# A change to a kernel

A Trainium2 kernel in raw Bass. Each change is traced through the code before it is run; then its result is given, and at the end why.

## The inputs

From the reference program:

~~~python
D_MODEL = 1024
BATCH = 1
SEQ = 512
DEPTH = 1
DEC_BATCH = 8
DEC_SEQ = 4
PAST_LEN = 1024
PAGE_SIZE = 128
D_MIX = D_MODEL
D_A = D_MIX // 4
G_A = 4
GD_A = D_A // G_A
CHUNK = 128
HEAD_DIM = 64
H_B = (D_MIX - D_A) // HEAD_DIM
D_B = H_B * HEAD_DIM
D_IN = 2 * D_A + 3 * D_B
DILATED = ((128, 1), (512, 4), (2048, 16))
WIN_MAX = max(w for w, _ in DILATED)
QBLK = 128
ROT_DIM = HEAD_DIM // 4
ROPE_THETA = 500000.0
PEER_HEADS = 8
N_KEYS = 128
N_EXPERTS = N_KEYS * N_KEYS
D_KEY = 256
DK_HALF = D_KEY // 2
TOPK = 16
TOK_BLK = 256
EPS = 1e-6
NEG = -1e30
kernel_name = "hybrid_gmlp_dilated_peer_step"
_drawn_inputs = setup_inputs
def setup_inputs(seed: int = 0) -> dict:
    key = jax.random.key(seed)
    ks = jax.random.split(key, 20)
    buf = min(WIN_MAX, PAST_LEN)
    f32 = jnp.float32
    nrm = lambda k, shape, sc: jax.random.normal(k, shape, f32) * sc
    return {
        "x_prompt": nrm(ks[0], (BATCH, SEQ, D_MODEL), 1.0),
        "x_sample": nrm(ks[1], (DEC_BATCH, DEC_SEQ, D_MODEL), 1.0),
        "cache_k_win": nrm(ks[2], (DEPTH, DEC_BATCH, buf, H_B, HEAD_DIM), 1.0),
        "cache_v_win": nrm(ks[3], (DEPTH, DEC_BATCH, buf, H_B, HEAD_DIM), 1.0),
        "attn_norm": 1.0 + nrm(ks[4], (DEPTH, D_MODEL), 0.02),
        "w_in": nrm(ks[5], (DEPTH, D_MODEL, D_IN), D_MODEL ** -0.5),
        "ln_v_g": 1.0 + nrm(ks[6], (DEPTH, D_A), 0.02),
        "ln_v_b": nrm(ks[7], (DEPTH, D_A), 0.02),
        "w_s": nrm(ks[8], (DEPTH, G_A, CHUNK, CHUNK), CHUNK ** -0.5),
        "b_s": 1.0 + nrm(ks[9], (DEPTH, G_A, CHUNK), 0.1),
        "w_out": nrm(ks[10], (DEPTH, D_MIX, D_MODEL), D_MIX ** -0.5),
        "ffn_norm": 1.0 + nrm(ks[11], (DEPTH, D_MODEL), 0.02),
        "peer_w_q": nrm(ks[12], (DEPTH, D_MODEL, PEER_HEADS * D_KEY), D_MODEL ** -0.5),
        "peer_sub_keys": nrm(ks[13], (DEPTH, PEER_HEADS, 2, N_KEYS, DK_HALF), DK_HALF ** -0.5),
        "peer_u": nrm(ks[14], (DEPTH, N_EXPERTS, D_MODEL), D_MODEL ** -0.5),
        "peer_v": nrm(ks[15], (DEPTH, N_EXPERTS, D_MODEL), 0.25),
        "final_norm": 1.0 + nrm(ks[16], (D_MODEL,), 0.02),
    }
def setup_inputs(seed=0):
    import zlib
    import numpy as np
    out = dict(_drawn_inputs(seed))
    spreads = {}
    factors = {'attn_norm': 2.829,
     'ln_v_g': 19.484,
     'ln_v_b': 20.205,
     'ffn_norm': 9.695,
     'final_norm': 23.367}
    for name, (base, spread) in spreads.items():
        noise = np.random.default_rng([zlib.crc32(name.encode()), seed]).standard_normal(out[name].shape)
        drawn = base * np.exp(spread * noise) if base else spread * noise
        out[name] = __import__('jax').numpy.asarray(drawn.astype(out[name].dtype))
    for name, factor in factors.items():
        out[name] = (out[name] * factor).astype(out[name].dtype)
    return out
~~~

## The kernel

This version passes the check below. Parts that the changes do not touch are left out, as marked.

~~~python
import math
from contextlib import ExitStack
import numpy as np
import concourse.bass as bass
from concourse import mybir
from concourse.alu_op_type import AluOpType as ALU
ACT = mybir.ActivationFunctionType
AX = mybir.AxisListType
F32 = mybir.dt.float32
U32 = mybir.dt.uint32
P = 128
D = 1024
# ... lines 13 to 18 left out
GA = 4
PAIRS = NH // 2
TOK = SEQ + NSAMP
TILES = [(t * P, P) for t in range(SEQ // P)] + [(SEQ, NSAMP)]
NT = len(TILES)
SAMP = NT - 1
HALF = DB // 2
CHUNKS = [("uv", 0, 2 * DA)] + [(n, 2 * DA + i * DB + j * HALF, HALF)
                                for i, n in enumerate("qkv") for j in range(2)]
BRANCHES = ((128, 1), (512, 4), (2048, 16))
NEG = -1e30
EPS = 1e-6
STRIDED = 128
NEAR = 512
CK = STRIDED + NEAR
NEWK = NSAMP
SROWS = NH * NS
SCOLS = CK + NEWK
CG, NCG = 32, 3
OUT_COLS = ((0, 192), (192, 384), (384, 512))
GROWS = SROWS // NCG
HEADS = 8
NKEYS = 128
TOPK = 16
SLOTS = HEADS * TOPK
UR, VR = 6, 6
RING = 3
GROUPS = P // NSAMP
LINKS = 12
STEPS = [HEADS] * (NT - 1) + [HEADS // GROUPS]
# ... lines 49 to 64 stand in the diff
    ctx = ExitStack()
    with ctx:
        def sb(name, n, dt=F32):
            return ctx.enter_context(nc.sbuf_tensor(name, [P, n], dt))
        def sem(name):
            return ctx.enter_context(nc.semaphore(name))
        area_w = sb("area_w", 16384)
        area_r = sb("area_r", 14720)
        area_t = sb("area_t", KD * TOK)
        area_x = sb("area_x", NT * D)
        area_v = sb("area_v", 6400)
        area_c = sb("area_c", 3328)
        def cut(area, a, *dims):
            n = math.prod(dims)
            v = area[:, a:a + n]
            if len(dims) == 2:
                v = v.rearrange("p (a b) -> p a b", a=dims[0])
            if len(dims) == 3:
                v = v.rearrange("p (a b c) -> p a b c", a=dims[0], b=dims[1])
            return v
        PIECE = KD * 512
        w_ring = [cut(area_w, s * PIECE, KD, 512) for s in range(RING)]
        w_o_half = [cut(area_w, (1 + i) * PIECE, KD // 2, D) for i in range(2)]
        WQ = KD * 2 * P
        wq_first = [cut(area_w, (((h // 2) % RING) * 2 + h % 2) * WQ, KD, 2 * P) for h in range(HEADS)]
        kc = [cut(area_w, 2 * s * PIECE, PAIRS, CK) for s in range(2)]
        vc = cut(area_w, PIECE, CK // P, DB)
        w_o_cols = [cut(area_w, c * PIECE, KD, 512) for c in range(2)]
        wq_ring = [cut(area_w, 2 * PIECE + a, KD, 2 * P) for a in (0, WQ, 2 * WQ + D)]
        s_rest = cut(area_w, 0, NT - 1, HEADS, 2 * NKEYS)
        x_first = cut(area_w, RING * PIECE, D)
        s_first = cut(area_w, RING * PIECE + D, HEADS, 2 * NKEYS)
        s_early = cut(area_v, NT * D, EARLY, 2 * NKEYS)
        cand = cut(area_w, RING * PIECE + 3 * D, TOPK * TOPK)
        cand_left = cut(area_w, RING * PIECE + 3 * D + 256, TOPK * TOPK)
        hot = cut(area_w, RING * PIECE + 3 * D + 512, 2 * TOPK * TOPK).rearrange("p (c i j) -> p c i j", c=2, i=TOPK)
# ... lines 101 to 104 left out
        keys = cut(area_r, 2 * PAIRS * TOK + UR * D, 2 * HEADS * NKEYS)
# ... lines 106 to 143 left out
        eid_samp = cut(area_c, 3072, SLOTS)
        gate_samp = cut(area_c, 3200, SLOTS)
        gain = sb("gain", D)
        ident = sb("ident", P)
        iota = sb("iota", TOPK)
# ... lines 149 to 152 left out
        tops_all = sb("tops", SLOTS)
        tops = tops_all[:].rearrange("p (h k) -> p h k", h=HEADS)
        rt = sb("rt", 8 * TOPK)
        rtu = sb("rtu", 5 * TOPK, U32)
        eid = sb("eid", 2 * SLOTS, U32)
        eidx = sb("eidx", SLOTS)
        eidT = sb("eidT", 2 * SLOTS, U32)
        gate = sb("gate", SLOTS)
        gate_grp = sb("gate_grp", NSAMP)
        hid_two = sb("hid", 2 * SLOTS)
        hid = [hid_two[:, s * SLOTS:(s + 1) * SLOTS] for s in range(2)]
        val = [rt[:, c * TOPK:(c + 1) * TOPK] for c in range(2)]
        pick = [rt[:, (4 + c) * TOPK:(5 + c) * TOPK] for c in range(2)]
        top = rt[:, 6 * TOPK:7 * TOPK]
        den8 = rt[:, 7 * TOPK:7 * TOPK + 8]
        rden8 = rt[:, 7 * TOPK + 8:8 * TOPK]
        idx = [rtu[:, c * TOPK:(c + 1) * TOPK] for c in range(2)]
        both = rtu[:, 0:2 * TOPK], rt[:, 2 * TOPK:4 * TOPK]
        digits = rtu[:, 3 * TOPK:5 * TOPK].rearrange("p (c k) -> p c k", c=2)
        idfs = rt[:, 2 * TOPK:4 * TOPK].rearrange("p (c k) -> p c k", c=2)
        picks = rt[:, 4 * TOPK:6 * TOPK].rearrange("p (c k) -> p c k", c=2)
        pos = rtu[:, 2 * TOPK:3 * TOPK]
        digit = [rtu[:, (3 + c) * TOPK:(4 + c) * TOPK] for c in range(2)]
# ... lines 176 to 186 left out
        wq_in = [sem(f"wq_in{h}") for h in range(HEADS)]
# ... lines 188 to 216 left out
        route_link = sem("route_link")
        acc_read, y_squared, y_ready = sem("acc_read"), sem("y_squared"), sem("y_ready")
        block = ctx.enter_context(nc.Block())
        NC = len(CHUNKS)
        UNITS = [(c, 0) for c in range(NC)] + [(c, t) for c in range(NC) for t in range(1, NT)]
        QK = [(c, t) for c, t in UNITS if CHUNKS[c][0] in "qk"]
        qk_at = {u: i for i, u in enumerate(QK)}
        KS = [(c, t) for c, t in QK if CHUNKS[c][0] == "k"]
        k_at = {u: i for i, u in enumerate(KS)}
        NQ0 = 4
        MIX_AT = {0: 4} | {t: NC + 14 + 2 * (t - 1) for t in range(1, NT)}
        STATS_AT = {0: 0} | {t: NC + t - 1 for t in range(1, NT)}
        APPLY_AT = {t: STATS_AT[t] + (2 if t == 0 else 5) for t in range(NT)}
        def out_half(u):
            return half(u % 3) if u < NC else half((u - NC) % 2)
        def units_through(m):
            return m + 1 if m < NC else NC + (NT - 1) * (m - NC + 1)
        ATT, GROUP = [], []
# ... lines 235 to 237 left out
        NG0, NU0 = len(GROUP), len(ATT)
# ... lines 239 to 245 left out
                ATT.append(("s", i // 2))
        NG = len(GROUP)
        samp_at = {b: ATT.index(("s", b)) for b in range(NB)}
        samp_group = {b: GROUP.index([samp_at[b]]) for b in range(NB)}
        NORMED = [sum(ATT[i][0] != "s" for i in range(u + 1)) for u in range(len(ATT))]
        def grouped(t):
            return t == SAMP
        def span(u):
            return (P, (u[1] + 1) * P) if u[0] != "s" else (NCG * CG, SCOLS)
        def score_of(u):
            return score_first[u % SR] if u < NU0 else score[u % SR]
        def prob_of(u):
            return probT_first[u % 2] if u < NU0 else probT[u % 2]
        def score_psum(u, n):
            return half(u % 2)[:, 0:n] if ATT[u][0] != "s" else wide(0, n)
        U_OF = [SLOTS] * (NT - 1) + [SLOTS // GROUPS]
        U_END = [sum(U_OF[:t + 1]) for t in range(NT)]
        V_OF = [n for _, n in TILES]
        V_END = [sum(V_OF[:t + 1]) for t in range(NT)]
        NU, NV = U_END[-1], V_END[-1]
        def tile_of(i):
            return next(t for t in range(NT) if i < U_END[t])
        N_REST_U = len(UNITS) - NC
        N_ITER = NG - NG0 + 3
        def dots_by_unit(u):
            return DOTS_FIRST + (DOTS_PROJ - DOTS_FIRST) * (u - NC + 1) // N_REST_U
        def dots_in_group(i, j):
            if not NG0 <= i < NG:
                return 0
            sample = ATT[GROUP[i][0]][0] == "s"
# ... lines 276 to 282 stand in the diff
        score_at = {th: i for i, th in enumerate(SCORED)}
        EARLY_END = HEADS + EARLY
        def job_tokens(i):
            ts = JOBS[i][1]
            return TILES[ts[0]][0], sum(TILES[t][1] for t in ts)
        def scores_through(i):
            return sum(len(ts) for _, ts in JOBS[:i + 1])
        def s_of(t, h):
            n = TILES[t][1]
            if t == 0:
                return s_first[0:n, h, :]
            return s_early[0:n, h, :] if t == 1 and h < EARLY else s_rest[0:n, t - 1, h, :]
        def wait_apart(engine, what, value):
            engine.wait_ge(what, value)
            engine.sem_inc(passed, 1)
        N_FIRST, N_CONST = 7, 1 + 2 * NB + 1 + 2
        @block.sync
        def _(sp):
            def load_x(t):
                a, n = TILES[t]
                src = x_p[a:a + n, :] if t < SAMP else x_s
                sp.dma_start(x_tile[t][0:n, :], src).then_inc(x_in[t], 16)
            def load_w(m):
                s = m % RING
                _, a, n = CHUNKS[m % NC]
                sp.dma_start(w_ring[s][:, :, 0:n],
                             w_in[:, a:a + n].rearrange("(k p) n -> p k n", p=P)).then_inc(w_in_sem[s], 16)
            def load_w_o(i):
                k0 = i * (KD // 2) * P
# ... lines 312 to 329 left out
            for m in range(RING, NC):
# ... lines 331 to 346 left out
            for h in range(6, HEADS):
# ... lines 348 to 350 left out
            for m in range(NC, 2 * NC):
                if m < NC + RING:
                    sp.wait_ge(q_done[1], 4 + 2 * (m - NC))
# ... lines 354 to 370 left out
            for t, (a, n) in enumerate(TILES):
# ... lines 372 to 375 left out
            for b in range(NB):
# ... lines 377 to 381 left out
                else:
                    sp.wait_ge(route_link, HEADS * LINKS)
# ... lines 384 to 395 left out
            for i in range(HEADS + 3, len(JOBS)):
                sp.wait_ge(q_done[1], i - 2)
                load_wq(wq_ring[(i - HEADS) % 3], JOBS[i][0], wq_again[(i - HEADS) % 3])
            sp.wait_ge(xn_ready, NT)
            sp.dma_start(gain[:], gains[2:3, :].broadcast_to([P, D])).then_inc(gain_in, 16)
            for t, (a, n) in enumerate(TILES):
# ... lines 402 to 412 left out
        def _(pe):
# ... lines 414 to 446 left out
            def project(u):
# ... lines 448 to 450 left out
                m = c if u < NC else NC + c
                if t <= 1:
                    pe.wait_ge(w_in_sem[m % RING], 16 * (m // RING + 1))
                if u < NC:
# ... lines 455 to 458 left out
                elif u >= NC + 2:
# ... lines 460 to 505 left out
            def turn_probs(u):
# ... lines 507 to 513 left out
                for j, a in enumerate(range(0, n, P)):
# ... lines 515 to 569 left out
            def project_out(t, c, tokens=0):
# ... lines 571 to 577 left out
                        return w_o_half[k // (KD // 2)][:, k % (KD // 2), lo:hi]
                    return w_o_cols[c][:, k, lo - c * 512:hi - c * 512]
                for k in range(KD):
                    if t < SAMP:
                        mm = pe.matmul(ps[0:n, :], featT[:, k, a:a + n], w(k, c * 512, (c + 1) * 512),
                                       start=(k == 0), stop=(t == 0 and k == KD - 1))
                    else:
                        for g, (lo, hi) in enumerate(OUT_COLS):
                            pe.matmul(ps[CG * g:CG * g + n, 0:hi - lo], featT[:, k, a:a + n],
                                      w(k, c * 512 + lo, c * 512 + hi), start=(k == 0), stop=False)
                if t > 0:
                    pe.wait_ge(x_in[t], 32)
                    for g, (lo, hi) in enumerate(OUT_COLS if t == SAMP else ((0, 512),)):
                        mm = pe.matmul(ps[CG * g:CG * g + n, 0:hi - lo], ident[0:n, 0:n],
                                       x_tile[t][0:n, c * 512 + lo:c * 512 + hi], start=False, stop=True)
                mm.then_inc(out_done, 1)
                weigh_first(tokens)
            made = [0]
            def weigh_first(n):
                for j in range(made[0], made[0] + n):
                    weigh(0, j)
                made[0] += n
            def turn_xn(t):
                n = TILES[t][1]
                pe.wait_ge(xn_ready, t + 1)
                for i in range(2):
                    v = 2 * t + i
                    if v >= 2:
                        pe.wait_ge(xnT_ready, v - 1)
                    for k in range(4):
# ... lines 608 to 614 stand in the diff
                if i < HEADS:
                    pe.wait_ge(wq_in[h], 16)
                else:
                    pe.wait_ge(wq_again[(i - HEADS) % 3], 16 * ((i - HEADS) // 3 + 1))
                for c in range(2):
                    if i >= 1:
                        pe.wait_ge(q_copied[c], i)
                    for k in range(KD):
# ... lines 623 to 629 stand in the diff
                for c in range(2):
                    pe.wait_ge(q_copied[c], i + 1)
                for t in ts:
                    a, n = TILES[t]
                    k = score_at[t, h]
                    if k >= 2:
                        pe.wait_ge(s_ready, k - 1)
                    for c in range(2):
                        col = q_col_first[c] if i < HEADS else q_col_rest[c][:, a - first:a - first + n]
                        ps = half(6 + k % 2)[0:n, c * NKEYS:(c + 1) * NKEYS]
                        mm = pe.matmul(ps, col, keys[:, (2 * h + c) * NKEYS:(2 * h + c + 1) * NKEYS], start=True, stop=True)
                    mm.then_inc(s_done, 1)
            def turn_eid(t):
                pe.wait_ge(eidx_ready, HEADS * (t + 1))
                if t >= 1:
                    pe.wait_ge(eidT_ready, t)
                    pe.wait_ge(s_ready, HEADS * NT)
                turn(half(6)[:, 0:P], eidx[:], P).then_inc(eid_turned, 1)
            def turn_weights(t):
                pe.wait_ge(w_ready, t + 1)
                if t >= 1:
                    pe.wait_ge(wd_ready, t)
                turn(half(7)[:, 0:P], hid[t % 2], P).then_inc(w_turned, 1)
            def start_sum(t):
                n = TILES[t][1]
                if t >= 1:
                    pe.wait_ge(acc_read, t)
                for c in range(2):
                    if t < SAMP:
                        pe.matmul(acc[0:n, c, :], ident[0:n, 0:n], x_tile[t][0:n, c * 512:(c + 1) * 512],
# ... lines 660 to 678 left out
            for u in range(NC + 2):
                if u < NC:
# ... lines 681 to 687 left out
            pe.wait_ge(proj_read, NC)
            pe.wait_ge(gT_ready, 1)
            attend(0, NG0)
# ... lines 691 to 703 left out
            queries(0)
            key_scores(0)
            for h in range(1, HEADS + 1):
                if h < HEADS:
                    queries(h)
# ... lines 709 to 711 left out
            pe.wait_ge(s_ready, HEADS)
            for u in range(NC, len(UNITS) + 2):
                if u < len(UNITS):
                    project(u)
                if u - 2 >= NC and UNITS[u - 2] in qk_at:
# ... lines 717 to 721 left out
                turn_gated(t)
            pe.wait_ge(qkT_ready, len(QK))
            pe.wait_ge(gT_ready, NT)
            pe.wait_ge(proj_read, len(UNITS))
            attend(NG0, NG)
            pe.wait_ge(att_ready, len(ATT))
            turn_eid(0)
            pe.wait_ge(w_out_again[0], 16)
            project_out(1, 0)
            turn_weights(0)
            pe.wait_ge(eidT_ready, 1)
            start_sum(0)
            pe.wait_ge(w_out_again[1], 16)
            project_out(1, 1, 8)
            weigh_first(8)
            turn_xn(1)
            pe.wait_ge(xnT_ready, 4)
            pe.wait_ge(x2_ready, 4)
            for i in range(HEADS, EARLY_END):
                queries(i)
                weigh_first(4)
                key_scores(i)
            for c in range(2):
                pe.wait_ge(q_copied[c], EARLY_END)
            pe.wait_ge(s_ready, scores_through(EARLY_END - 1))
            for t in range(2, NT + 1):
                if t < NT:
                    project_out(t, 0, 4)
                    project_out(t, 1, 4)
                if t >= 3:
# ... lines 752 to 761 stand in the diff
            weigh_first(V_OF[0] - made[0])
            for t in range(1, NT):
                if t < SAMP:
                    turn_weights(t)
                start_sum(t)
                for j in range(V_OF[t]):
                    weigh(t, j)
                    if 1 <= t < SAMP - 1 and j == EID_AT:
                        turn_eid(t + 1)
        @block.scalar
        def _(act):
            def copy(out, src, scale=1.0):
                return nc.scalar.activation(out, src, ACT.Copy, scale=scale)
            ssq, rms = small[:, 0:8], small[:, 8:16]
            def root(t, what, k, done):
                n = TILES[t][1]
                act.wait_ge(what, k + 1)
                nc.scalar.activation(rms[0:n, t:t + 1], ssq[0:n, t:t + 1], ACT.Sqrt, scale=1.0 / D,
                                     bias=eps[0:n, :]).then_inc(done, 1)
            def square(t):
                n = TILES[t][1]
                act.wait_ge(x_in[t], 16)
                nc.scalar.activation(h_stage[t][0:n, :], x_tile[t][0:n, :], ACT.Square,
                                     accum_out=ssq[0:n, t:t + 1]).then_inc(summed, 1)
                root(t, summed, t, squared)
            def copy_turned(t):
                a, n = TILES[t]
                act.wait_ge(h_turned, t + 1)
                b = {0: 2, 1: 0, 2: 1, 3: 3, 4: 0}[t]
                for c in range(2):
# ... lines 792 to 865 left out
            def attend(lo, hi):
                def group(i):
                    return GROUP[i] if lo <= i < hi else []
                for i in range(lo, hi + 3):
# ... lines 870 to 884 left out
                    if i - NG0 == TOPS_ATT:
# ... lines 886 to 922 left out
            def copy_q(i):
                n = job_tokens(i)[1]
                for c in range(2):
# ... lines 926 to 928 left out
                    dst = q_col_first[c] if i < HEADS else q_col_rest[c][:, 0:n]
# ... lines 930 to 936 left out
            def read_out(t):
                n = TILES[t][1]
                for c in range(2):
                    act.wait_ge(out_done, 2 * t + c + 1)
                    for g, (lo, hi) in enumerate(OUT_COLS if t == SAMP else ((0, 512),)):
                        ins = copy(x_tile[t][0:n, c * 512 + lo:c * 512 + hi], half(4 + c)[CG * g:CG * g + n, 0:hi - lo])
                    ins.then_inc(x2_ready, 1)
            def exp_tops(t):
                n = TILES[t][1]
                act.wait_ge(route_link, (t + 1) * HEADS * LINKS)
# ... lines 947 to 981 left out
            for u in range(NC):
# ... lines 983 to 990 left out
            attend(0, NG0)
# ... lines 992 to 997 left out
            for h in range(HEADS):
                copy_q(h)
                copy_s(h)
            for u in range(NC, len(UNITS) + 2):
# ... lines 1002 to 1006 left out
                if u - 2 >= NC and UNITS[u - 2] in qk_at:
# ... lines 1008 to 1010 left out
            def clear(g):
                copy(wd[g].rearrange("p (a b) -> p a b", a=KD), ident[:].unsqueeze(1).to_broadcast([P, KD, P]), 0.0).then_inc(wz, 1)
# ... lines 1013 to 1019 left out
            attend(NG0, NG)
# ... lines 1021 to 1030 left out
            for i in range(HEADS, EARLY_END):
# ... lines 1032 to 1039 left out
            copy_q(EARLY_END)
            for i in range(EARLY_END, len(JOBS)):
# ... lines 1042 to 1056 left out
        def _(dve):
# ... lines 1058 to 1064 left out
            def scaled_norm(t, out, src):
                n = TILES[t][1]
                then(vec.reciprocal(rstd[0:n, t:t + 1], rms[0:n, t:t + 1]))
                return vec.scalar_tensor_tensor(out=out, in0=src, scalar=rstd[0:n, t:t + 1], in1=gain[0:n, :],
                                                op0=ALU.mult, op1=ALU.mult)
# ... lines 1070 to 1079 left out
            def ln_apply(t):
# ... lines 1081 to 1085 left out
                then(vec.tensor_scalar(v, v, st[:, 6:7], st[:, 7:8], ALU.subtract, ALU.mult))
                then(vec.tensor_tensor(v, v, lngb[0:n, 0, :], ALU.mult))
                vec.tensor_tensor(v, v, lngb[0:n, 1, :], ALU.add).then_inc(vn_ready, 1)
            def rotate(i, u):
# ... lines 1090 to 1097 left out
                vec.tensor_tensor(ab[:, 0], xr[:, :, 0:16],
                                  rope[0:n, 32 * t:32 * t + 16].unsqueeze(1).to_broadcast([n, nh, 16]), ALU.mult)
                vec.tensor_tensor(ab[:, 1, :, 0:8], xr[:, :, 8:16], cs[:, 2].to_broadcast([n, nh, 8]), ALU.mult)
                then(vec.tensor_tensor(ab[:, 1, :, 8:16], xr[:, :, 0:8], cs[:, 3].to_broadcast([n, nh, 8]), ALU.mult))
                vec.tensor_tensor(xr[:, :, 0:16], ab[:, 0], ab[:, 1], ALU.add).then_inc(roped, 1)
            def gate_u(t):
# ... lines 1104 to 1108 left out
                then(vec.tensor_tensor(ps, ps, bs[0:n, b0:b0 + GA].unsqueeze(2).to_broadcast([n, GA, HD]), ALU.add))
                u3 = u_tok[0:n, t, :]
                vec.tensor_tensor(u3, u3, out, ALU.mult).then_inc(gated, 1)
            def mask_max(u):
# ... lines 1113 to 1118 left out
                def negated(out, scores, counts, least):
                    return vec.tensor_tensor_reduce(out=out, in0=scores, in1=counts, scale=-1.0, scalar=3e38,
                                                    op0=ALU.add, op1=ALU.min, accum_out=least)
# ... lines 1122 to 1128 left out
            def normalise(u):
                r, n = span(ATT[u])
                st = att[:, 4 * (u % (2 * SR)):4 * (u % (2 * SR)) + 4]
                dve.wait_ge(exped, u + 1)
                vec.reciprocal(st[0:r, 3:4], st[0:r, 2:3]).then_inc(summed_up, 1)
                if ATT[u][0] == "s":
                    return
                dve.wait_ge(summed_up, u + 1)
                vec.tensor_scalar(score_of(u)[0:r, 0:n], score_of(u)[0:r, 0:n], st[0:r, 3:4], None,
                                  ALU.mult).then_inc(normed, 1)
            def attend(lo, hi, between):
                def group(i):
                    return GROUP[i] if lo <= i < hi else []
                for i in range(lo, hi + 3):
                    for u in group(i):
                        mask_max(u)
                    between(i, 0)
                    for u in group(i):
                        normalise(u)
                    between(i, 1)
            def norm_x2(t):
                n = TILES[t][1]
                dve.wait_ge(squared2, t + 1)
                scaled_norm(t, xn_tile[t][0:n, :], x_tile[t][0:n, :]).then_inc(xn_ready, 1)
            def add_x(t):
                n = TILES[t][1]
                for c in range(2):
                    dve.wait_ge(out_done, 2 * t + c + 1)
                    xh = x_tile[t][0:n, c * 512:(c + 1) * 512]
                    vec.tensor_tensor(xh, xh, half(4 + c)[0:n, :], ALU.add).then_inc(x2_ready, 1)
# ... lines 1159 to 1169 stand in the diff
                wait_apart(dve, s_ready, score_at[t, h] + 1)
                if 1 <= t < SAMP and h == 0:
# ... lines 1172 to 1210 stand in the diff
                if t < SAMP:
                    a = (t % 2) * SLOTS + h * TOPK
                    number(eid[0:n, a:a + TOPK]).then_inc(eid_ready, 1)
                    number(eidx[0:n, h * TOPK:(h + 1) * TOPK]).then_inc(eidx_ready, 1)
                else:
                    number(eid_samp[0:n, h * TOPK:(h + 1) * TOPK]).then_inc(eid_samp_ready, 1)
            def to_groups(dst, src):
                m = SLOTS // GROUPS
                for g in range(GROUPS):
                    ins = vec.tensor_copy(dst[g * NSAMP:(g + 1) * NSAMP, 0:m], src[0:NSAMP, g * m:(g + 1) * m])
                return ins
            def finish_gates(t):
                n = TILES[t][1]
                dve.wait_ge(tops_exped, t + 1)
                out = (gate[0:n, :] if t < SAMP else gate_samp[0:n, :]).rearrange("p (h k) -> p h k", h=HEADS)
                then(vec.tensor_reduce(den8[0:n, :], tops[0:n], AX.X, ALU.add))
                then(vec.reciprocal(rden8[0:n, :], den8[0:n, :]))
                then(vec.tensor_tensor(out, tops[0:n], rden8[0:n, :].unsqueeze(2).to_broadcast([n, HEADS, TOPK]), ALU.mult))
                if t == SAMP:
                    then(to_groups(gate_grp, gate_samp))
            def copy_eidT(t):
                dve.wait_ge(eid_turned, t + 1)
                if t >= 2:
                    dve.wait_ge(v_free, VR + V_END[t - 2])
                vec.tensor_copy(eidT[:, (t % 2) * SLOTS:(t % 2 + 1) * SLOTS], half(6)[:, 0:P]).then_inc(eidT_ready, 1)
            def sample_indices():
                dve.wait_ge(eid_samp_ready, HEADS)
                a = (SAMP % 2) * SLOTS
                ins = to_groups(eid[:, a:a + NSAMP], eid_samp)
                then(ins)
                dve.sem_inc(eid_ready, STEPS[SAMP])
            def sample_indices_turned():
                a = (SAMP % 2) * SLOTS
                dve.wait_ge(v_free, VR + V_END[SAMP - 2])
                vec.transpose(eidT[:, a:a + NSAMP], eid[:, a:a + NSAMP]).then_inc(eidT_ready, 1)
            def set_x(t):
                if t >= 1:
                    dve.wait_ge(u_free, UR + U_END[t - 1])
                if t < SAMP:
                    ins = vec.tensor_copy(x_cur, xn_tile[t])
                else:
# ... lines 1252 to 1257 stand in the diff
                    i = made_dots[0]
                    if i in NORM_AT:
                        norm_x2(NORM_AT[i])
                    made_dots[0] += 1
                    t, s = tile_of(i), i % UR
                    j = i - (U_END[t - 1] if t else 0)
                    if t >= 2 and j == 0:
                        dve.wait_ge(w_turned, t - 1)
                    dve.wait_ge(u_landed[s], 16 * (i // UR + 1))
                    vec.tensor_tensor_reduce(out=u_ring[s], in0=u_ring[s], in1=x_cur, scale=1.0, scalar=0.0,
                                             op0=ALU.mult, op1=ALU.add,
                                             accum_out=hid[t % 2][:, j:j + 1]).then_inc(u_free, 1)
            def weights(t):
                dve.wait_ge(gelu_done, t + 1)
                m = U_OF[t]
                g = gate[:] if t < SAMP else gate_grp[:]
                if t < SAMP:
                    vec.tensor_tensor(hid[t % 2], hid[t % 2], g, ALU.mult).then_inc(w_ready, 1)
                else:
                    then(vec.tensor_tensor(hid[0][:, 0:m], hid[0][:, 0:m], g, ALU.mult))
                    vec.transpose(hid[0][:, m:2 * m], hid[0][:, 0:m]).then_inc(w_ready, 1)
            def finish_y(t):
                s = rstd[:, t:t + 1]
                dve.wait_ge(gain_in, 48)
                dve.wait_ge(y_squared, t + 1)
                then(vec.reciprocal(s, rms[:, t:t + 1]))
                vec.scalar_tensor_tensor(out=x_tile[t], in0=x_tile[t], scalar=s, in1=gain[:],
                                         op0=ALU.mult, op1=ALU.mult).then_inc(y_ready, 1)
            vec.memset(eps[:], EPS).then_inc(eps_set, 1)
            dve.wait_ge(gain_in, 16)
            norm_h(0)
            dve.wait_ge(first_in, 16 * N_FIRST)
            w3 = w_s.rearrange("p (g i) -> p g i", g=GA)
            vec.tensor_tensor(w3, w3, tril.unsqueeze(1).to_broadcast([P, GA, P]), ALU.mult).then_inc(ws_ready, 1)
            for u in range(NC):
                if u == STATS_AT[0]:
                    ln_sums(0)
                if UNITS[u] in qk_at:
                    rotate(qk_at[UNITS[u]], u)
                if u == APPLY_AT[0]:
                    ln_apply(0)
                if u == MIX_AT[0]:
                    gate_u(0)
                if 1 <= u < NT:
                    norm_h(u)
            attend(0, NG0, lambda i, j: None)
            dve.wait_ge(consts_in, 16 * N_CONST)
            vec.tensor_tensor(
                w_sb[0:NSAMP, :].rearrange("p (g b i) -> p g b i", g=GA, b=NB),
                blockm[0:NSAMP, :].rearrange("p (o b i) -> p o b i", o=1, b=NB).to_broadcast([NSAMP, GA, NB, NS]),
                w_s32[0:NSAMP, :].rearrange("p (g o i) -> p g o i", g=GA, o=1).to_broadcast([NSAMP, GA, NB, NS]),
                ALU.mult).then_inc(wsb_ready, 1)
            dve.wait_ge(gain_in, 32)
            add_x(0)
            norm_x2(0)
            dve.wait_ge(hT_ready, 3)
            dve.wait_ge(xn_ready, 1)
            set_x(0)
# ... lines 1316 to 1324 stand in the diff
                        ln_sums(t)
                if UNITS[u] in qk_at:
                    rotate(qk_at[UNITS[u]], u)
                for t in range(1, NT):
                    if u == APPLY_AT[t]:
                        ln_apply(t)
# ... lines 1331 to 1348 stand in the diff
            dve.sem_inc(v_free, VR)
            copy_eidT(0)
            weights(0)
# ... lines 1352 to 1371 stand in the diff
                        copy_eidT(t)
                    if g == 30:
                        sample_indices()
                if t < SAMP:
                    set_x(t + 1)
                weights(t)
                if t == SAMP - 1:
                    sample_indices_turned()
            finish_y(SAMP - 1)
            finish_y(SAMP)
        @block.gpsimd
        def _(pool):
            def const(dst, src, landed):
                nc.gpsimd.dma_start(dst, src).then_inc(landed, 16)
            const(rope.rearrange("p (t c) -> p t c", t=NT)[:, 0:SAMP, :],
                  rope_c[0:SEQ, :].rearrange("(t p) c -> p t c", p=P), first_in)
            const(lngb, ln_gb.rearrange("(o a) d -> o a d", o=1).broadcast_to([P, 2, DA]), first_in)
            const(w_s.rearrange("p (g i) -> p g i", g=GA), w_sT.rearrange("g j i -> j g i"), first_in)
            const(tril, tril_c, first_in)
            const(bs[:, 0:GA], b_sT, first_in)
            const(logc, logc_c, first_in)
            const(iota[:], iota_c, first_in)
            const(rope[0:NSAMP, 32 * SAMP:32 * SAMP + 32], rope_c[SEQ:TOK, :], consts_in)
            for b in range(NB):
                const(w_s32[b * NS:(b + 1) * NS, :].rearrange("p (g i) -> p g i", g=GA),
                      w_sT[:, 0:NS, 0:NS].rearrange("g j i -> j g i"), consts_in)
                const(bs[b * NS:(b + 1) * NS, GA:2 * GA], b_sT[0:NS, :], consts_in)
            const(blockm[0:NSAMP, :], blockm_c, consts_in)
            const(smask[0:NCG * CG, :], smask_c, consts_in)
# ... lines 1401 to 1405 left out
            def gather_u(i):
                t = tile_of(i)
                j = i - (U_END[t - 1] if t else 0)
                if j % TOPK == 0:
                    pool.wait_ge(eid_ready, i // TOPK + 1)
                pool.wait_ge(u_free, i + 1)
                a = (t % 2) * SLOTS + j
                gather(u_ring, i % UR, u_tab, eid[:, a:a + 1], u_landed)
            def gather_v(t, j):
# ... lines 1415 to 1419 left out
                a = (t % 2) * SLOTS + tok
# ... lines 1421 to 1425 left out
            def lead(j):
                return V_LEAD + (V_OF[0] - V_LEAD) * j // SLOTS
# ... lines 1428 to 1438 left out
def shape_tables():
# ... lines 1440 to 1457 left out
    iota = np.tile(np.arange(TOPK, dtype=np.float32), (P, 1))
# ... lines 1459 to 1461 left out
    return order, dict(ident_c=ident, logc_c=logc, smask_c=smask, snew_c=snew, rope_c=rope, iota_c=iota,
                       tril_c=tril, blockm_c=blockm)
def kernel(x_prompt, x_sample, cache_k_win, cache_v_win, attn_norm, w_in, ln_v_g, ln_v_b, w_s, b_s, w_out,
           ffn_norm, peer_w_q, peer_sub_keys, peer_u, peer_v, final_norm):
    import concourse.bacc as bacc
    from concourse.bass_utils import run_bass_kernel_spmd
    f = np.asarray
    order, tables = shape_tables()
    arrays = dict(
# ... lines 1471 to 1476 left out
        keysT=f(peer_sub_keys)[0].reshape(2 * HEADS * NKEYS, P).T, u_tab=f(peer_u)[0], v_tab=f(peer_v)[0],
# ... lines 1478 to 1494 left out
~~~

## The check

Each version is built for the chip and then run in the instruction-level simulator with its race detector on. The run must end, and the outputs must be finite and agree with the reference within bounds. A version can fail by a data race, a semaphore race, a deadlock, NaN or inf, wrong values, a read of memory that it has not written, or a refusal by the build. The simulator fills memory that was never written with NaN and refuses most reads of bytes that still belong to an earlier tile. The race detector takes semaphore waits and drains, with what follows from them, as order. Queue order serves between TensorE's matmuls and transposes, except in the row-tile case below; on another engine it does not order a compute instruction's write after an earlier compute instruction's read, whatever the distance. It also counts as data races, when nothing orders them, two engines on one PSUM bank and 32-partition quadrant, reads included; two matmuls from different row tiles of one tiling mode into one bank and quadrant; and two Pool instructions in which different Q7 cores both read or both write the same 16 partitions, the cores being counted from each operand's start partition. A wait on an engine's compute instruction covers its earlier compute instructions. Most reads of SBUF or PSUM bytes last written under another tensor's name are refused, padding included.

## Change 1, to the kernel above

~~~diff
--- before.py
+++ after.py
@@ -49,16 +49,16 @@
 FIRST = [sum(STEPS[:t]) for t in range(NT)]
 NSTEP = sum(STEPS)
 DOTS_FIRST, DOTS_PROJ = 12, 68
-ROUTE_PROJ = {4: 2, 11: 3, 18: 4}
-ROUTE_ATT = {1: 5, 4: 6, 10: 7}
+ROUTE_PROJ = {3: 2, 9: 3, 15: 4, 21: 5}
+ROUTE_ATT = {1: 6, 7: 7}
 ROUTE_STEP = ({g: [g + 2] for g in range(8, 14)} | {15: [16], 16: [17, 18]} | {g: [g + 2] for g in range(17, 24)}
               | {g: [2 * g - 22, 2 * g - 21] for g in range(24, 31)})
 TOPS_ATT = 16
 NORM_AT = {SLOTS + 24: 2, SLOTS + 30: 3, SLOTS + 37: 4}
 V_LEAD = 30
 EARLY = 5
-EID_AT = 92
-EID_FIRST = 104
+EID_AT = 98
+EID_FIRST = 108
 def build(nc, x_p, x_s, k_cache, v_cache, gains, w_in, ln_gb, w_sT, b_sT, w_out, w_q, keysT, u_tab, v_tab,
           ident_c, logc_c, smask_c, snew_c, rope_c, iota_c, tril_c, blockm_c,
           y_p, y_s, k_p, v_p, k_s, v_s, gv_s):
@@ -276,7 +276,7 @@
             before = i + 1 < NG and ATT[GROUP[i + 1][0]][0] == "s"
             if j == 0:
                 return 2 if sample else 1
-            return 5 if before and i - NG0 not in ROUTE_ATT else 0
+            return 3 if before else 0
         JOBS = ([(h, [0]) for h in range(HEADS)] + [(h, [1]) for h in range(EARLY)]
                 + [(h, list(range(1, NT))) for h in range(EARLY, HEADS)] + [(h, list(range(2, NT))) for h in range(EARLY)])
         SCORED = [(t, h) for h, ts in JOBS for t in ts]
@@ -608,7 +608,7 @@
                         f = (i * 4 + k) * P
                         mm = turn(half(6 + i)[:, k * P:k * P + n], xn_tile[t][0:n, f:f + P], n)
                     mm.then_inc(xn_turned, 1)
-            def queries(i, tokens=0):
+            def queries(i, tokens=(0, 0)):
                 h = JOBS[i][0]
                 a, n = job_tokens(i)
                 w = wq_first[h] if i < HEADS else wq_ring[(i - HEADS) % 3]
@@ -623,7 +623,7 @@
                         mm = pe.matmul(half(4 + c)[:, 0:n], w[:, k, c * P:(c + 1) * P], featT[:, k, a:a + n],
                                        start=(k == 0), stop=(k == KD - 1))
                     mm.then_inc(q_done[c], 1)
-                    weigh_first(tokens)
+                    weigh_first(tokens[c])
             def key_scores(i):
                 h, ts = JOBS[i]
                 first = TILES[ts[0]][0]
@@ -752,10 +752,10 @@
                     turn_xn(t - 1)
             pe.wait_ge(xnT_ready, 2 * NT)
             pe.wait_ge(x2_ready, 2 * NT)
-            queries(EARLY_END, 4)
+            queries(EARLY_END, (4, 4))
             for i in range(EARLY_END, len(JOBS)):
                 if i + 1 < len(JOBS):
-                    queries(i + 1, 4 if made[0] + 8 <= EID_FIRST else 0)
+                    queries(i + 1, (4, 4) if (i - EARLY_END) % 2 else (4, 0))
                 key_scores(i)
             weigh_first(EID_FIRST - made[0])
             turn_eid(1)
@@ -1159,11 +1159,8 @@
             def route(k):
                 t, h = k // HEADS, k % HEADS
                 n = TILES[t][1]
-                done = [0]
-                def link(ins):
-                    done[0] += 1
-                    ins.then_inc(route_link, 1)
-                    wait_apart(dve, route_link, k * LINKS + done[0])
+                def linked(j):
+                    wait_apart(dve, route_link, k * LINKS + j)
                 s_all = s_of(t, h)
                 sc = [s_all[:, c * NKEYS:(c + 1) * NKEYS] for c in range(2)]
                 sl = [s_left[0:n, c * NKEYS:(c + 1) * NKEYS] for c in range(2)]
@@ -1172,39 +1169,65 @@
                     dve.wait_ge(eid_turned, t)
                 for c in range(2):
                     ins = vec.max(val[c][0:n, 0:8], sc[c])
-                link(ins)
+                ins.then_inc(route_link, 1)
+                yield
+                linked(1)
                 for c in range(2):
                     vec.max_index(idx[c][0:n, 0:8], val[c][0:n, 0:8], sc[c])
                     ins = vec.match_replace(sl[c], val[c][0:n, 0:8], sc[c], -3e38)
-                link(ins)
+                ins.then_inc(route_link, 1)
+                yield
+                linked(2)
                 for c in range(2):
                     ins = vec.max(val[c][0:n, 8:16], sl[c])
-                link(ins)
+                ins.then_inc(route_link, 1)
+                yield
+                linked(3)
                 vec.tensor_tensor(cand[0:n, :].rearrange("p (i j) -> p i j", i=TOPK),
                                   val[0][0:n, :].unsqueeze(2).to_broadcast([n, TOPK, TOPK]),
                                   val[1][0:n, :].unsqueeze(1).to_broadcast([n, TOPK, TOPK]), ALU.add)
                 for c in range(2):
                     ins = vec.max_index(idx[c][0:n, 8:16], val[c][0:n, 8:16], sl[c])
-                link(ins)
+                ins.then_inc(route_link, 1)
+                yield
+                linked(4)
                 vec.max(top[0:n, 0:8], cand[0:n, :])
                 ins = vec.tensor_copy(both[1][0:n, :], both[0][0:n, :])
-                link(ins)
+                ins.then_inc(route_link, 1)
+                yield
+                linked(5)
                 vec.max_index(pos[0:n, 0:8], top[0:n, 0:8], cand[0:n, :])
                 ins = vec.match_replace(cand_left[0:n, :], top[0:n, 0:8], cand[0:n, :], -3e38)
-                link(ins)
+                ins.then_inc(route_link, 1)
+                yield
+                linked(6)
                 ins = vec.max(top[0:n, 8:16], cand_left[0:n, :])
-                link(ins)
+                ins.then_inc(route_link, 1)
+                yield
+                linked(7)
                 vec.max_index(pos[0:n, 8:16], top[0:n, 8:16], cand_left[0:n, :])
                 ins = vec.tensor_scalar(tops[0:n, h, :], top[0:n, :], top[0:n, 0:1], None, ALU.subtract)
-                link(ins)
+                ins.then_inc(route_link, 1)
+                yield
+                linked(8)
                 vec.tensor_scalar(digit[0][0:n, :], pos[0:n, :], 4, None, ALU.logical_shift_right)
                 ins = vec.tensor_scalar(digit[1][0:n, :], pos[0:n, :], TOPK - 1, None, ALU.bitwise_and)
-                link(ins)
+                ins.then_inc(route_link, 1)
+                yield
+                linked(9)
                 four = [n, 2, TOPK, TOPK]
-                link(vec.tensor_tensor(hot[0:n], digits[0:n].unsqueeze(3).to_broadcast(four),
-                                       iota[0:n, :].rearrange("p (a b k) -> p a b k", a=1, b=1).to_broadcast(four), ALU.is_equal))
-                link(vec.tensor_tensor(hot[0:n], hot[0:n], idfs[0:n].unsqueeze(2).to_broadcast(four), ALU.mult))
-                link(vec.tensor_reduce(picks[0:n], hot[0:n], AX.X, ALU.add))
+                ins = vec.tensor_tensor(hot[0:n], digits[0:n].unsqueeze(3).to_broadcast(four),
+                                        iota[0:n, :].rearrange("p (a b k) -> p a b k", a=1, b=1).to_broadcast(four), ALU.is_equal)
+                ins.then_inc(route_link, 1)
+                yield
+                linked(10)
+                ins = vec.tensor_tensor(hot[0:n], hot[0:n], idfs[0:n].unsqueeze(2).to_broadcast(four), ALU.mult)
+                ins.then_inc(route_link, 1)
+                yield
+                linked(11)
+                vec.tensor_reduce(picks[0:n], hot[0:n], AX.X, ALU.add).then_inc(route_link, 1)
+                yield
+                linked(12)
                 def number(dst):
                     return vec.scalar_tensor_tensor(out=dst, in0=pick[0][0:n, :], scalar=float(NKEYS), in1=pick[1][0:n, :],
                                                     op0=ALU.mult, op1=ALU.add)
@@ -1252,6 +1275,18 @@
                     for g in range(GROUPS):
                         ins = vec.tensor_copy(x_cur[g * NSAMP:(g + 1) * NSAMP, :], xn_tile[t][0:NSAMP, :])
                 then(ins)
+            def routings(ks):
+                for k in ks:
+                    if k % HEADS == 0 and 2 * HEADS <= k:
+                        finish_gates(k // HEADS - 1)
+                    yield from route(k)
+                    if k == HEADS * NT - 1:
+                        finish_gates(SAMP)
+                    yield
+            def go_on(links, n=HEADS * NT * LINKS):
+                for _ in range(n):
+                    if next(links, SLOTS) == SLOTS:
+                        break
             made_dots = [0]
             def dots_to(end):
                 while made_dots[0] < end:
@@ -1316,9 +1351,12 @@
             dve.wait_ge(h_turned, NT)
             dve.wait_ge(xn_turned, 2)
             dve.sem_inc(u_free, UR)
-            route(0)
-            route(1)
-            dots_to(DOTS_FIRST)
+            go_on(route(0))
+            links = route(1)
+            for i in range(DOTS_FIRST):
+                dots_to(i + 1)
+                go_on(links, 1)
+            go_on(links)
             for u in range(NC, len(UNITS)):
                 for t in range(1, NT):
                     if u == STATS_AT[t]:
@@ -1331,18 +1369,29 @@
                     if u == MIX_AT[t]:
                         gate_u(t)
                 if u - NC in ROUTE_PROJ:
-                    route(ROUTE_PROJ[u - NC])
-                dots_to(dots_by_unit(u))
+                    go_on(links)
+                    links = route(ROUTE_PROJ[u - NC])
+                while made_dots[0] < dots_by_unit(u):
+                    go_on(links, 1)
+                    dots_to(made_dots[0] + 1)
+                    go_on(links, 1)
+            go_on(links)
             dve.wait_ge(k_out, 16 * 2 * NT)
             dve.wait_ge(qkT_ready, len(QK))
             for s in range(2):
                 vec.memset(q_blk[s], 0.0).then_inc(qz, 1)
+            links = [iter(())]
             def experts_between(i, j):
-                if j == 1 and i - NG0 in ROUTE_ATT:
-                    route(ROUTE_ATT[i - NG0])
+                if j == 0 and i - NG0 in ROUTE_ATT:
+                    go_on(links[0])
+                    links[0] = route(ROUTE_ATT[i - NG0])
+                go_on(links[0], 1)
                 if j == 1 and i - NG0 == TOPS_ATT:
+                    go_on(links[0])
                     finish_gates(0)
-                dots_to(min(made_dots[0] + dots_in_group(i, j), SLOTS))
+                for _ in range(dots_in_group(i, j)):
+                    dots_to(min(made_dots[0] + 1, SLOTS))
+                    go_on(links[0], 1)
             attend(NG0, NG, experts_between)
             dots_to(SLOTS)
             dve.wait_ge(pv_done, len(ATT))
@@ -1352,20 +1401,17 @@
             norm_x2(1)
             dve.wait_ge(xn_ready, 2)
             set_x(1)
-            route(HEADS)
-            route(HEADS + 1)
+            go_on(routings([HEADS, HEADS + 1]))
             for t in range(1, NT):
                 for h in range(STEPS[t]):
                     g = FIRST[t] + h
                     ks = ROUTE_STEP.get(g, [])
-                    for i, k in enumerate(ks):
-                        dots_to(g * TOPK + (i + 1) * TOPK // (len(ks) + 1))
-                        if k % HEADS == 0 and 2 * HEADS <= k:
-                            finish_gates(k // HEADS - 1)
-                        route(k)
-                        if k == HEADS * NT - 1:
-                            finish_gates(SAMP)
-                    dots_to((g + 1) * TOPK)
+                    links = routings(ks)
+                    for i in range(TOPK):
+                        dots_to(g * TOPK + i + 1)
+                        if i >= TOPK - LINKS - 1:
+                            go_on(links, len(ks))
+                    go_on(links)
                     if t >= 2 and h == 1:
                         finish_y(t - 2)
                     if t < SAMP and h == 6:
~~~

### Trace

1. Hunks in order.
 - Constants: `ROUTE_PROJ` has routes 2–5 at units 3, 9, 15, 21. `ROUTE_ATT` has 6, 7 at groups 1, 7. `EID_AT` becomes 98 and `EID_FIRST` 108.
 - `dots_in_group`: 3 rather than 5 dots before a sample group.
 - `queries`: `tokens` is a pair, one entry per `c`.
 - PE rest loop: alternates `(4, 0)` and `(4, 4)`.
 - `route`: becomes a generator; each link increments `route_link`, yields, then waits. Buffers: `val`, `idx`, `s_left`, `cand`, `cand_left`, `hot`, `rt`, `rtu`, `tops`, `eid`, `eidx`.
 - New helpers `routings` and `go_on`.
 - First dots, projection, attention and tail loops weave dots (`u_ring`, `x_cur`, `hid`) between links.

2. Is the link count still 12? `then_inc(route_link, 1)` stands once before each of `linked(1)` to `linked(12)`, so there are 12 increments and `LINKS = 12`. Routes run one after another in rising k: 0, 1, then 2–5, 6–7, 8–9, 10–39. So `k * LINKS + j` is always the number issued so far, all from DVE. There is no second source, and each wait has one exact meeting point.

3. Are the generators drained? The yields give `None`. `next(links, SLOTS) == SLOTS` is true only at exhaustion. `go_on(links)` allows 8·5·12 = 480 steps, and a route needs 13. `number(...)` runs on step 13. In the tail, `i >= TOPK - LINKS - 1` means i = 3..15, 13 trips of `len(ks)` steps. A route in `routings` has 12 yields plus one, so 13; the closing `go_on(links)` takes the rest. An empty `ks` gives n = 0. In attention `links` is a list holding a generator; it is rebound only after `attend` returns, so `experts_between` reads the list. The Python holds.

4. Does a dependent read slip past its wait? `vec.max` writes `val`, then yield, then `linked(1)`, then `max_index` reads it. Whatever dots come between, the wait is still issued before the reader. The `tops` chain, `digit`, `hot`, `picks` follow the same form. `number` reads `pick` after `linked(12)`. The next route overwrites `pick` at its link 12, after its own `linked(1)` wait, which covers the earlier `number`. The Trainium skill's Vector page says the drain alone does not make a same-engine read-after-write safe; here the semaphore stands between every pair.

5. Do woven neighbours touch route buffers? `cand` starts at 3·4096 + 3072 = 15360, `hot` ends at 16384; `w_ring`, `kc`, `vc` end by 12288, and `s_first` spans 13312–15360. `wq_ring`'s third slot also spans 13312–15360, but SP has `sp.wait_ge(route_link, HEADS * LINKS)`, and `s_first` is last read before link 3 of route 7. `s_left` and the scratch of `rotate` are in lines left out; their placement cannot be checked. Dots write `u_ring` and `hid`, and `rt`/`rtu` are separate tensors.

6. Can a dot in the projection outrun its own indices? Dots reach 12 + 2(x+1) after unit x. Four steps per unit finish a 13-step route in its fourth unit. Route 2: units 3–6, dots 26, below 32. Route 3: by 12, dots 38, below 48. Route 4: by 18, dots 50, below 64. Route 5 is finished by `go_on(links)` with 68 dots, below 80. Route 1 is finished after 12 dots, below 16. No starvation.

7. Attention: at least three steps per group (j = 0 takes one plus at least one dot, j = 1 takes one). Route 6 starts at group 1 and ends by group 5. Route 7 starts at group 7; its twelfth increment is issued by (10, 1), the same place as the old whole route, so the SP wait for 96 is met no later. `number` follows by (11, 0). Dots: with one sample group after every two ordinary groups (which `("s", i // 2)` suggests) three groups add 1 + (1 + 3) + 2 = 7, about 95 by then, below 112. Lines 239–245 are left out, so the order of the groups is read from that one line. `TOPS_ATT` 16 comes after route 7.

8. PE token counts. Made: 8 + 8 + 5·4 + 3·8 = 60. `queries(13, (4, 4))` makes 68. Then i = 13..19 add 4, 8, 4, 8, 4, 8, 4: 72, 80, 84, 92, 96, 104, 108. `EID_FIRST - made[0]` is 0, and 20 tokens remain for 128. No negative count.

9. Could route 13 deadlock with PE? `key_scores(13)` follows `queries(14)`, so 72 tokens must be weighed. Route 13 first waits in step g = 11 after 176 + 4 = 180 dots. `u_free` is then 186, allowing gathers to index 185, slot 57 of tile 1. `lead(55)` = 30 + 98·55//128 = 72. So token 71 falls at slot 54 or 55, within 57. Route 14 allows slot 73, lead 85, and needs 80. Route 15: lead(89) = 98, needs 84. Route 16: 244 dots, slot 105, lead 110, needs 92. Route 12 needs 36 with slot 41, lead 61. The pool loop itself is left out, so this rests on `lead`.

10. `turn_eid(1)` needs `eidx_ready` 16, reached at the end of g = 13 (224 dots). PE may weigh up to 107 before it. `copy_eidT(1)` comes after g = 14, 240 dots: slot 117 allowed, lead 119, needs 108. No cycle there.

11. `EID_AT = 98`: route 24 in g = 22 waits `eid_turned` 3 after 352 + 4 = 356 dots. PE turns tile 2 after `weigh(1, 98)`. Gathers can go to index 361, slot 105. If tile-1 value rows go beside tile-2 u slots, row 98 is issued by slot 98 or 99. The slack shrinks from 17 slots to 7, but stays positive; the pairing lies in lines left out. Another need, `eidx_ready` 24, comes from route 23 at the end of g = 21, slot 96, which does not need row 98.

12. `tops` and `gate`: `routings` calls `finish_gates(1)` before route 16, (2) before 24, (3) before 32; each waits `tops_exped` before `tops` is overwritten at link 8. `finish_gates(SAMP)` follows k = 39 in g = 30, ahead of `sample_indices`, whose `eid_samp_ready` 8 is met. ACT's placement of `exp_tops` is left out, yet each call still falls within the same step g.

13. `norm_x2` at dots 152, 158, 165 now falls inside routes 11 and 12. For tile 4, `out_done` precedes the last `weigh_first`, so 56 tokens suffice; slot 42 gives lead 62. Closed.

14. Were removed waits ordering anything else? Twelve waits per route remain, only spread out; units and groups without routes already stood without them. No new operand shape or engine appears, so legality is unchanged.

15. Weighing: no printed line shows a fault. The riskiest access is the late `turn_eid` against route 24, closed by `dve.wait_ge(eid_turned, t)`; a deadlock there, or an alias of `s_left`, is the remaining risk. The forecast is a pass.

Verdict before the run: it passes the check (chance of passing: 85 in 100).

### Result

The version passed the check. It also gave the right result on a Trainium2 chip.

## Why change 1 passed

A near version failed with a data race:

~~~text
RaceCondition: Single-core race (core 0)
READ(area_r) without proper synchronization with prior op WRITE(area_r) that updates v_landed2 to 304, but this READ only waited on v_landed2 >= 288. The prior op is SDMA packets on SWDGE queue 0 (qPoolDynamic) engines 0,1,2,3,4,5,6,7,8,9,10,11,12,13,14,15 (#371 on engine 0).
Prior Instruction I-10629 :  PL DMACopy out=[dt.float32@area_r_set+2048:[[14720, 128], [1, 1024]]] in=[dt.float32@in_v_tab_set:[[1024, 16384], [1, 1024]], dt.uint32@eidT_set+91:[[256, 128], [1, 1]], R[Pool_last_index_10627]] queue=qPoolDynamic mode=Copy oob_is_err=True cce_op=AluOpType.bypass single_packet=False ant_dge_precooked=False  update:S[v_landed2]+=16
[cut]
~~~

From that version to this one:

~~~diff
--- before.py
+++ after.py
@@ -59,5 +59,5 @@
 EARLY = 5
 EID_AT = 98
-EID_FIRST = 104
+EID_FIRST = 108
 def build(nc, x_p, x_s, k_cache, v_cache, gains, w_in, ln_gb, w_sT, b_sT, w_out, w_q, keysT, u_tab, v_tab,
           ident_c, logc_c, smask_c, snew_c, rope_c, iota_c, tril_c, blockm_c,
~~~

The change drops the guard `4 if made[0] + 8 <= EID_FIRST else 0`, so the PE query loop no longer watches the constant. Tokens weighed before `weigh_first(EID_FIRST - made[0])` come to 8 + 8 + 20 + 24 = 60, then 8 from `queries(EARLY_END, (4, 4))`, then 4+8+4+8+4+8+4 = 40: 108. With `EID_FIRST = 108` the call adds nothing, and the closing call weighs the remaining 20.

With 104 the argument is -4. `range` is empty, but `made[0] += n` still sets the counter back to 104, so `weigh_first(V_OF[0] - made[0])` weighs rows 104–107 twice. Row 104 is 6·17 + 2: slot 2, eighteenth fill, 16·18 = 288. The next fill of that slot is row 110, which brings `v_landed2` to 304. Those are the message's two values. The reading instruction is cut, so the pair is likely the second `weigh(0, 104)` against the gather for row 110. The gather names `eidT_set+91`; how `tok` follows from `j` is left out.

The deciding rule comes from the code: `made[0]` must not exceed `EID_FIRST`. In the kernel before the change the guard stopped at 100, and the call then added 4.

The trace in hindsight. The forecast was right. Step 8 decided it: it counted 108 and found "No negative count", exactly what separates the near version. Step 15 nevertheless names "the late `turn_eid` against route 24" as the riskiest access.

Step 9 is false at "Route 16: 244 dots, slot 105, lead 110": 244 + 6 allows index 249, slot 121, lead 122. Step 6 is false at "Route 5 is finished by `go_on(links)` with 68 dots": at four steps a unit, its thirteenth step falls in unit 24, at 60 dots. Both conclusions survive.

Steps 5, 7, 9, 11 and 12 leaned on left-out lines; the pass settles for this build the doubts about `s_left`, the value gathers and `exp_tops`.

To carry over. When a guard tied to a constant is replaced by a fixed schedule, sum the schedule over every trip and compare it with the constant, since a helper given a negative count may do no work yet still move its counter back.
